# A change to a kernel

A Trainium2 kernel in raw Bass. Each change is traced through the code before it is run; then its result is given, and at the end why.

## The inputs

From the reference program:

~~~python
D_MODEL = 1024
BATCH = 1
SEQ = 256
DEPTH = 1
HEAD_DIM = 128
HEADS_PER_GROUP = 4
ATTN_GROUPS = ((128, 1), (512, 4), (2048, 16))
N_ATTN_GROUPS = len(ATTN_GROUPS)
ATTN_HEADS = HEADS_PER_GROUP * N_ATTN_GROUPS
ATTN_QK_WIDTH = ATTN_HEADS * HEAD_DIM
ATTN_OUT_WIDTH = HEADS_PER_GROUP * HEAD_DIM
BLOCK = 128
ROPE_THETA = 500000.0
ROPE_DIM = HEAD_DIM // 4
SSM_WIDTH = 512
SSM_GROUP = 16
SSM_GROUPS = SSM_WIDTH // SSM_GROUP
SSM_STATE = 64
DT_MIN = 0.001
DT_MAX = 0.1
D_FF = -(-8 * D_MODEL // (3 * 256)) * 256
PLE_DIM = 256
EPS = 1e-6
IN_WIDTH = 3 * ATTN_QK_WIDTH + SSM_WIDTH + 2 * D_MODEL
DEPTH_2 = 2
GRID_W = 64
CTX_LEN = 256
N_MIXERS = 4
Q_BLOCK = 128
ROPE_THETA_2 = 10000.0
NORM_EPS = 1e-6
CONV_WIDTH = 31
CONV_PAD = CONV_WIDTH // 2
GQA_HEADS = 16
GQA_KV_HEADS = 4
GQA_GROUP = GQA_HEADS // GQA_KV_HEADS
GQA_HEAD_DIM = D_MODEL // GQA_HEADS
POOL_WINDOWS = (2, 4, 8, 16)
POOL_GROUP = D_MODEL // len(POOL_WINDOWS)
MLA_HEADS = 16
MLA_NOPE = 64
MLA_V = 64
def setup_inputs(seed=0):
    out = dict(first_inputs(seed))
    for name, value in second_inputs(seed + 1).items():
        if name != "x":
            out[name + "_2"] = value
    return out
def setup_inputs(seed=0):
    import zlib
    import numpy as np
    out = dict(_drawn_inputs(seed))
    spreads = {}
    factors = {'g_mix': 3.822,
     'a_re': 8.0,
     'a_im': 3.353,
     'log_dt': 3.443,
     'b_re': 4.783,
     'b_im': 4.719,
     'c_re': 4.659,
     'c_im': 4.687,
     'ctx_2': 4.027,
     'norm1_g_2': 5.177,
     'conv_b_dw_2': 8.0,
     'conv_ln_g_2': 5.015,
     'conv_ln_b_2': 8.0,
     'gqa_q_norm_2': 8.0,
     'gqa_k_norm_2': 8.0}
    for name, (base, spread) in spreads.items():
        noise = np.random.default_rng([zlib.crc32(name.encode()), seed]).standard_normal(out[name].shape)
        drawn = base * np.exp(spread * noise) if base else spread * noise
        out[name] = __import__('jax').numpy.asarray(drawn.astype(out[name].dtype))
    for name, factor in factors.items():
        out[name] = (out[name] * factor).astype(out[name].dtype)
    return out
~~~

## The kernel

This version passes the check below. Parts that the changes do not touch are left out, as marked.

~~~python
from contextlib import ExitStack
import numpy as np
import concourse.bass as bass
from concourse import mybir
ALU = mybir.AluOpType
ACT = mybir.ActivationFunctionType
F32 = mybir.dt.float32
F32R = mybir.dt.float32r
I32 = mybir.dt.int32
AX_X = mybir.AxisListType.X
P = 128
TR = 8
D = 1024
KD = D // P
T1 = 256
HD = 128
NHG = 4
# ... lines 18 to 36 left out
PHASES = [("in", 28), ("attnproj", 2), ("glu", 4), ("out", 4), ("ffn", 22), ("down", 11), ("ple", 5),
          ("pw1", 8), ("pw2", 4), ("ff1a", 16), ("ff2a", 16), ("qkv", 6), ("wo", 4), ("ff1b", 16), ("ff2b", 16)]
FIRST = {}
_b = 0
for _name, _n in PHASES:
    FIRST[_name] = _b
# ... lines 43 to 46 left out
MODS = 48
HALVES = 48
class Pos:
    def __init__(self, b, l, i=0):
        self.b, self.l, self.q, self.k, self.h = b + 4 * i, l + 4 * i, b // 4 + i, b % 4, l // 2 + 2 * i
        self.least = l
def each_block(eng, phase, body, roll=True):
    b0, n = FIRST[phase], COUNT[phase]
    l = 0
    while l < n:
        if roll and l >= 4 and (b0 + l) % 4 == 0 and n - l >= 8:
            quads = (n - l - 1) // 4
            with eng.Fori(0, quads) as i:
                for k in range(4):
                    body(Pos(b0 + l + k, l + k, i))
            l += 4 * quads
# ... lines 63 to 76 stand in the diff
CW = sum(w for _, w in CONSTS)
def program(nc, I, out):
    ctx = ExitStack()
    with ctx:
        def sb(name, shape, dt=F32):
            return ctx.enter_context(nc.sbuf_tensor(name, shape, dt))
        def sem(name):
            return ctx.enter_context(nc.semaphore(name))
# ... lines 85 to 89 left out
        X = sb("X", [P, 2, KD, T1])
        cst = sb("cst", [P, CW])
        C = {}
# ... lines 93 to 97 left out
        rstd = sb("rstd", [P, 512])
# ... lines 99 to 101 left out
        scc = sb("scc", [P, 46])
        stat = sb("stat", [P, 64])
        A = sb("A", [P, 22016])
        def area(start, n):
            return A[:, start:start + n]
# ... lines 107 to 143 left out
        hid1 = area(0, DFF // P * T1)
        sg1 = area(6144, 1024).rearrange("p (r w) -> p r w", r=2)
        tg1 = area(7168, 1024).rearrange("p (r w) -> p r w", r=2)
        pin = area(8192, 512)
# ... lines 148 to 166 stand in the diff
        gtab = area(17408, 512).rearrange("p (s t) -> p s t", s=2)
        gt1 = area(4608, 1024).rearrange("p (r w) -> p r w", r=2)
# ... lines 169 to 172 left out
        pb = [ctx.enter_context(nc.psum_tensor(f"bank{n}", [P, 512], F32)) for n in range(8)]
        landed = [sem(f"raw_landed{n}") for n in range(RAW)]
        whi_ready = sem("whi_ready")
        wlo_ready = sem("wlo_ready")
        block_done = sem("block_done")
# ... lines 178 to 184 stand in the diff
        mod_ready = sem("mod_ready")
        x_landed = sem("x_landed")
        cst_landed = sem("cst_landed")
        ssm_landed = sem("ssm_landed")
        mask_landed = sem("mask_landed")
# ... lines 190 to 196 stand in the diff
        ctx_summed = sem("ctx_summed")
        ctx_std = sem("ctx_std")
# ... lines 199 to 204 left out
        nlo_ready = sem("nlo_ready")
        evac = {name: sem("evac_" + name) for name, _ in PHASES}
# ... lines 207 to 242 left out
        sig_ready = sem("sig_ready")
# ... lines 244 to 250 left out
        xlo_ready = sem("x_lo_ready")
        plep_ready = sem("plep_ready")
# ... lines 253 to 264 stand in the diff
        cen_ready = sem("centred_ready")
        vsq_ready = sem("var_sq_ready")
        vsum_done = sem("var_sum_done")
        lstd_ready = sem("ln_std_ready")
        lnx_ready = sem("ln_scaled_ready")
        lns_ready = sem("ln_silu_ready")
        lny_ready = sem("ln_silu_product_ready")
        lnhi_ready = sem("ln_hi_ready")
# ... lines 273 to 279 stand in the diff
        gq_n = sem("gq_normed")
        gq_rot = sem("gq_rotated")
# ... lines 282 to 321 left out
        def _(sync):
            def load(phase, p):
                if p.least >= 4 or FIRST[phase] >= 4:
                    sync.wait_ge(wlo_ready, p.b - 3)
                src = source(phase, p)
                dst = raw[:, p.k, :].rearrange("p (c m) -> p c m", c=src.shape[1])
                sync.dma_start(dst, src).then_inc(landed[p.k], 16)
            def load_mod(layer, t):
                ring_, landed_ = (modraw1, modraw1_landed) if layer else (modraw, modraw_landed)
                n = len(landed_)
# ... lines 332 to 339 stand in the diff
                    for l in range(28):
                        load(name, Pos(l, l))
                        if l == 1:
                            sync.dma_start(crw, I["ct"]).then_inc(ssm_landed, 16)
                            sync.dma_start(bl, I["bl"]).then_inc(ssm_landed, 16)
                        if 4 <= l:
                            load_mod(0, 2 * (l - 4))
                            load_mod(0, 2 * (l - 4) + 1)
                        if l == 4:
                            sync.dma_start(msk[:, 0:1152], I["masks"]).then_inc(mask_landed, 16)
                    continue
                if name == "out":
                    sync.wait_ge(s_used, TR)
                    sync.wait_ge(roped, 12)
                    sync.wait_ge(y_done, NTILE)
                    sync.dma_start(X[:, 1, :, :], I["ctx"]).then_inc(ctx_landed, 16)
# ... lines 356 to 376 stand in the diff
            sync.wait_ge(out_stored, 64)
        NU = [4, 4, 4, 8, 8, 8, 4]
# ... lines 379 to 382 left out
        SUM_BANK = [7, 0, 0, 2, 7, 7, 7]
# ... lines 384 to 401 left out
        def sums(pe, r):
            for u in range(NSQ[r]):
                pe.wait_ge(sq_ready, SQBASE[r] + u + 1)
                s = flat(SQ_AT[r], u)
                if NSQ[r] == 4:
                    mm = sum_pair(pe, pb[SUM_BANK[r]][:, 0:256], s, u)
                else:
                    mm = pe.matmul(pb[SUM_BANK[r]][:, :], C["ones"], s, start=(u == 0), stop=(u == 7))
                mm.then_inc(sq_used, 1)
        def std(act, r):
            w = 256 if NSQ[r] == 4 else 512
            act.wait_ge(sq_used, SQBASE[r + 1])
            act.activation(rstd[:, 0:w], pb[SUM_BANK[r]][:, 0:w], ACT.Sqrt, scale=1.0 / D, bias=epsb).then_inc(std_ready, 1)
        def hi_parts(act, r):
            for u in range(NU[r]):
                act.wait_ge(n_ready, NBASE[r] + u + 1)
                act.activation(ahi[:, 512 * u:512 * u + 512], flat(NB_AT[r], u), ACT.Copy).then_inc(nhi_ready, 1)
        def lo_parts(pool, r):
            for u in range(NU[r]):
                pool.wait_ge(nhi_ready, NBASE[r] - 4 * (r > 2) + u + 1)
                pool.tensor_tensor(alo[:, 512 * u:512 * u + 512], flat(NB_AT[r], u),
                                   ahi[:, 512 * u:512 * u + 512].bitcast(F32), ALU.subtract).then_inc(nlo_ready, 1)
        def wait_norm(pe, r, kc=None):
# ... lines 425 to 430 stand in the diff
        ROT_BANK = [0, 1, 0, 5, 4, 7]
        def units_of(l):
            return [e for e in range(6) if UNIT_BLOCK[e] == l]
        @block.scalar
        def _(act):
            chain = [0]
            def link(ins):
                chain[0] += 1
                ins.then_inc(ach, 1)
                act.wait_ge(ach, chain[0])
            def hi(p_b, q, k):
# ... lines 442 to 444 left out
                act.activation(whi[:, k % 2, :], raw[:, kk, :], ACT.Copy).then_inc(whi_ready, 1)
# ... lines 446 to 449 left out
            act.dma_start(cst[:, :], I["consts"]).then_inc(cst_landed, 16)
            act.dma_start(posw[:, 0, :].bitcast(I32), I["pos"]).then_inc(pos_landed, 16)
# ... lines 452 to 490 left out
            def attention_out(n):
                c0 = 2048 + 256 * (n // 2) + 128 * (n % 2)
                act.wait_ge(o_done, n + 1)
                act.activation(ahi[:, c0:c0 + 128], pb[6][:, 0:128], ACT.Copy).then_inc(ohi_ready, 1)
# ... lines 495 to 505 left out
            def yhi(c):
                act.wait_ge(gelu_ready, c + 1)
                act.activation(ahi[:, 3072 + 256 * c:3328 + 256 * c], u_s[:, c, :], ACT.Copy).then_inc(yhi_ready, 1)
            def mod_rows(layer, m):
                n = 6 * layer + m
# ... lines 511 to 518 stand in the diff
                    mod_rows(0, (l - 6) // 4)
                attention_early(l - GATE0)
                ahead(p)
                bank = pb[l % 2][:, :].rearrange("p (a t) -> p a t", a=2)
                act.wait_ge(block_done, p.b + 1)
                if l < Q0:
                    act.activation(u_s[:, 2 * l:2 * l + 2, :], bank, ACT.Copy).then_inc(evac["in"], 1)
                    if l == 1:
                        rotary_sines()
                elif l < K0:
                    act.activation(q_s[:, 2 * (l - Q0):2 * (l - Q0) + 2, :], bank, ACT.Copy).then_inc(evac["in"], 1)
                elif l < V0:
                    act.activation(k_s[:, 2 * (l - K0):2 * (l - K0) + 2, :], bank, ACT.Copy).then_inc(evac["in"], 1)
                elif l < GATE0:
                    if l == V0:
                        act.wait_ge(ct_ready, 1)
                    act.activation(v_s[:, :, 256 * (l - V0):256 * (l - V0) + 256], bank, ACT.Copy)\
                       .then_inc(evac["in"], 1)
# ... lines 537 to 615 left out
            for l in range(5):
# ... lines 617 to 623 left out
                else:
                    act.activation(area(8704 + 512 * (l - 1), 512), pb[3 + l][:, :], ACT.Sigmoid).then_inc(sig_ready, 1)
# ... lines 626 to 630 left out
            squares(act, 2, lambda u: [(evac["ple"], u + 1)])
            std(act, 2)
            last_ahead("ple")
            act.wait_ge(ctx_summed, 4)
            act.activation(rstd[:, 256:512], pb[1][:, 256:512], ACT.Sqrt, scale=1.0 / D, bias=epsb)\
# ... lines 636 to 674 stand in the diff
                    for m in range(2):
# ... lines 676 to 694 stand in the diff
                    act.wait_ge(vsum_done, u - 3)
# ... lines 696 to 702 stand in the diff
                   .then_inc(lns_ready, 1)
                if u >= 1:
                    v = u - 1
                    act.wait_ge(lny_ready, v + 1)
                    act.activation(ahi[:, 512 * v:512 * v + 512], cacc[:, v, :, :].rearrange("p s t -> p (s t)"),
                                   ACT.Copy).then_inc(lnhi_ready, 1)
            act.wait_ge(lny_ready, KD)
            act.activation(ahi[:, 512 * 7:4096], cacc[:, 7, :, :].rearrange("p s t -> p (s t)"),
                           ACT.Copy).then_inc(lnhi_ready, 1)
# ... lines 712 to 715 left out
            def relus(p):
# ... lines 717 to 719 left out
                for m in range(1 if one else 2):
                    if one:
                        n, w = p.l, 32 + p.l
                        par, src = (p.least % 2), pb[p.k]
                        first = p.least < 2
                    else:
                        n, w = p.l * 2 + m, p.l * 2 + m
                        par, src = m, pb[2 * p.k + m]
# ... lines 728 to 766 left out
            def head_std(e):
                n = UNITS[e]
                act.wait_ge(gq_ms, e + 1)
                act.activation(gsq[:, 512 * n:512 * n + 512], pb[MS_BANK[e]][:, :], ACT.Sqrt, scale=1.0 / 64,
                               bias=epsb).then_inc(gq_std, 1)
# ... lines 772 to 831 left out
        def _(dve):
            chain = [0]
            def link(ins):
                chain[0] += 1
                ins.then_inc(dch, 1)
                dve.wait_ge(dch, chain[0])
# ... lines 838 to 1126 left out
                    dve.tensor_tensor(xu, xu, s.rearrange("p (a t) -> p a t", a=2), ALU.add).then_inc(evac["ple"], 1)
# ... lines 1128 to 1133 left out
            def norm_mod(r, layer, shift, g):
# ... lines 1135 to 1138 left out
                for u in range(NU[r]):
                    nb = ring(NB_AT[r], u)
                    if u >= 4:
                        dve.wait_ge(nlo_ready, nb0 + u - 3)
# ... lines 1143 to 1147 left out
                    else:
                        link(dve.tensor_tensor(nb, X[:, 0, 2 * u:2 * u + 2, :],
                                               rstd[:, 0:256].unsqueeze(1).broadcast_to([P, 2, T1]), ALU.mult))
                        for a in range(2):
                            c = 2 * u + a
                            i = dve.tensor_scalar(nb[:, a, :], nb[:, a, :], amul[:, c, 0:1],
                                                  mods[:, layer, 8 * shift + c, 0:1], ALU.mult, ALU.add)
                    i.then_inc(n_ready, 1)
            last_ahead("ple")
            dve.wait_ge(ctx_std, 1)
# ... lines 1158 to 1195 stand in the diff
            dve.wait_ge(lstd_ready, 1)
            link(dve.reciprocal(rstd[:, :], rstd[:, :]))
            for u in range(KD):
                cu = cacc[:, u, :, :].rearrange("p s t -> p (s t)")
                link(dve.tensor_tensor(cu, cu, rstd[:, :], ALU.mult))
                dve.tensor_scalar(cu, cu, C["lng"][:, u:u + 1], C["lnb"][:, u:u + 1], ALU.mult, ALU.add)\
                   .then_inc(lnx_ready, 1)
                if u >= 1:
# ... lines 1204 to 1206 left out
                    dve.tensor_tensor(cv, cv, csq[:, v % 4, :], ALU.mult).then_inc(lny_ready, 1)
            cv = cacc[:, 7, :, :].rearrange("p s t -> p (s t)")
            dve.wait_ge(lns_ready, 8)
            dve.tensor_tensor(cv, cv, csq[:, 3, :], ALU.mult).then_inc(lny_ready, 1)
# ... lines 1211 to 1246 left out
            def head_rotate(e):
                n = UNITS[e]
                x = area(512 * n, 512)
                if n < 4:
                    part = x.rearrange("p (a t) -> p a t", a=2)
# ... lines 1252 to 1254 left out
                else:
                    part, rot = x[:, 0:256], pb[ROT_BANK[e]][:, 0:256]
# ... lines 1257 to 1320 left out
        def _(pool):
            chain = [0]
            def link(ins):
                chain[0] += 1
                ins.then_inc(pch, 1)
                pool.wait_ge(pch, chain[0])
# ... lines 1327 to 1382 left out
            for n in range(8):
                pool.wait_ge(evac["in"], GATE0 + n + 1)
# ... lines 1385 to 1394 left out
            hidden_lo(0, 0, 11, 512, hid1, 2048)
            pool.wait_ge(phi_ready, 1)
# ... lines 1397 to 1416 stand in the diff
                                   ahi[:, 512 * u:512 * u + 512].bitcast(F32), ALU.subtract).then_inc(lnlo_ready, 1)
            lo_parts(pool, 4)
# ... lines 1419 to 1442 left out
        def _(pe):
# ... lines 1444 to 1450 left out
            def feature_block(p, kn, outs, at, t, chunk_wait=None, free=False):
                pe.wait_ge(wlo_ready, p.b + 1)
                (wh, wl), w = tiles(p, kn)
                ms = range(w // P)
                for c, m in ([(c, m) for c in range(kn) for m in ms] if (chunk_wait or free) and t == 512 else
                             [(c, m) for m in ms for c in range(kn)]):
                    if chunk_wait and m == 0:
                        chunk_wait(c)
                    mm = three(outs(m), wh[:, c, P * m:P * m + P], wl[:, c, P * m:P * m + P],
                               ahi[:, at + t * c:at + t * c + t], alo[:, at + t * c:at + t * c + t],
                               c == 0, c == kn - 1)
                    if free and m == ms[-1] and c in (1, 3):
                        mm.then_inc(chunks_free, 1)
                mm.then_inc(block_done, 1)
            def token_block(p, t, na):
                pe.wait_ge(wlo_ready, p.b + 1)
                (wh, wl), _ = tiles(p, KD)
                for a in range(na):
                    for c in range(KD):
                        x0 = t * c + P * a
                        bank = pb[(p.l % 2 if na == 2 else 2 + a // 2)]
                        mm = three(bank[:, 256 * (a % 2):256 * (a % 2) + 256], ahi[:, x0:x0 + P], alo[:, x0:x0 + P],
                                   wh[:, c, :], wl[:, c, :], c == 0, c == KD - 1)
                mm.then_inc(block_done, 1)
            def row_block(p, at, t, last, bank0=0, tile_wait=None):
# ... lines 1476 to 1479 left out
                for c, m in ([(c, m) for m in range(8) for c in range(2)] if last else
# ... lines 1481 to 1484 left out
                    mm = three(o_, wh[:, c, P * m:P * m + P], wl[:, c, P * m:P * m + P],
                               ahi[:, s + t * c:s + t * c + t], alo[:, s + t * c:s + t * c + t],
                               p.least == 0 and c == 0 and m % per == 0, last and c == 1,
                               skip_group_check=True)
# ... lines 1489 to 1507 stand in the diff
                pick = C["ident"].rearrange("p (g w) -> p g w", g=4)[:, :, 0:2]
                for n in range(2):
                    x0 = 256 + 16 * m + 8 * n
                    mm = pe.matmul(pb[7][:, x0:x0 + 8], modrow[layer][:, m % 2, P * n:P * n + P], pick,
                                   start=True, stop=True)
                mm.then_inc(mod_turned, 1)
            pe.wait_ge(cst_landed, 16)
            sums(pe, 0)
            def ssm_bu(j):
                r = 32 * (j % 4)
                if j == 0:
                    pe.wait_ge(ssm_landed, 32)
                    pe.wait_ge(evac["in"], 2)
                if j >= 2:
                    pe.wait_ge(bu_used, j - 1)
                for s in range(2):
                    mm = pe.matmul(half(2 + 2 * (j % 2), s), bl[r:r + 32, j // 4, s, :], u_s[r:r + 32, j // 4, :],
                                   start=True, stop=True)
                mm.then_inc(bu_done, 1)
            def ssm_y(j):
# ... lines 1528 to 1533 left out
                for s in range(2):
                    mm = pe.matmul(pb[6][r:r + 32, 256 * (c % 2):256 * (c % 2) + 256], ct[:, s, j, :],
# ... lines 1536 to 1544 left out
            def scores(n):
# ... lines 1546 to 1550 left out
                for kt in range(1 + qt):
                    for g in range(NG):
                        mm = pe.matmul(pb[4 + kt][:, P * g:P * g + P], q_s[:, NHG * g + h, P * qt:P * qt + P],
                                       k_s[:, NHG * g + h, P * kt:P * kt + P], start=True, stop=True)
                mm.then_inc(s_done, 1)
            def turn_probs(n):
# ... lines 1557 to 1559 left out
                for kt in range(1 + n % 2):
                    for g in range(NG):
                        x0 = 384 * kt + P * g
                        mm = pe.transpose(pb[2 + kt][:, P * g:P * g + P], pr[:, n % 2, x0:x0 + P], C["ident"])
                mm.then_inc(pt_done, 1)
            def weigh(n):
# ... lines 1566 to 1572 left out
                for kt in range(1 + qt):
                    for g in range(NG):
                        mm = pe.matmul(pb[6][:, 0:128], v_s[:, kt, P * (NHG * g + h):P * (NHG * g + h) + P],
# ... lines 1576 to 1626 left out
            def pe_ffn(p):
                if p.least >= 4:
                    pe.wait_ge(evac["ffn"], 2 * p.h - 2)
                feature_block(p, KD, lambda m: half(p.k, m), 0, T1,
                              (lambda c: wait_norm(pe, 1, c)) if p.least == 0 else None)
# ... lines 1632 to 1636 left out
            for l in range(5):
# ... lines 1638 to 1640 left out
                else:
                    feature_block(p, KD, lambda m: half(3 + l, m), 0, T1,
# ... lines 1643 to 1647 left out
                        sum_pair(pe, pb[1][:, 256:512], flat(SQ_AT[3], u), u).then_inc(ctx_summed, 1)
# ... lines 1649 to 1660 stand in the diff
                    t = pieces.pop(0)
                    most -= 1
# ... lines 1663 to 1692 stand in the diff
                p = Pos(FIRST["pw2"] + l, l)
# ... lines 1694 to 1698 left out
                feature_block(p, KD, lambda m: pb[2 * p.k + m][:, :], 0, 512,
                              (lambda c: pe.wait_ge(lnlo_ready, c + 1)) if l == 0 else None)
            pe.wait_ge(evac["pw2"], 8)
            sums(pe, 4)
            def pe_ff1(p, one, r):
                if p.least >= 4:
                    pe.wait_ge(relu_ready, 32 + p.l - 3 if one else 2 * p.l - 6)
                feature_block(p, KD, (lambda m: half(p.k, m)) if one else (lambda m: pb[2 * p.k + m][:, :]), 0,
                              T1 if one else 512, (lambda c: wait_norm(pe, r, c)) if p.least == 0 else None,
                              not one and p.least == 15)
            each_block(pe, "ff1a", lambda p: pe_ff1(p, False, 4))
            def pe_ff2(p, name, n, at, t):
                pe.wait_ge(hlo_ready, n + 1 + p.l)
                row_block(p, at, t, p.least == COUNT[name] - 1, 0 if t == 512 else 4,
                          (lambda m: pe.wait_ge(relu_ready, 25 + m)) if t == 512 and p.least == 0 else None)
# ... lines 1714 to 1731 left out
            for l in range(7):
# ... lines 1733 to 1737 left out
                elif l < 6:
                    pe.wait_ge(wlo_ready, p.b + 1)
                    (wh, wl), _ = tiles(p, KD)
                    for m in range(2):
                        for c in range(KD):
                            mm = three(half(2 + l, m), wh[:, c, P * m:P * m + P], wl[:, c, P * m:P * m + P],
# ... lines 1744 to 1752 left out
            def gscores(h):
# ... lines 1754 to 1765 left out
                for qt in range(2):
                    mm = pe.matmul(pb[2 * (h % 2) + qt][:, :], qg[l0:l0 + 64, c, P * qt:P * qt + P],
# ... lines 1768 to 1830 left out
    return dict(ident=np.eye(P, dtype=f), ones=np.ones((P, P), f), halves=halves, rotg=rot, invf=invf), \
        gtab, np.concatenate(masks, axis=1)
def kernel(**a):
# ... lines 1834 to 1841 left out
        return np.concatenate([chunked(v[0]), chunked(v[1])], axis=1)
    parts = dict(own)
    parts.update(
        gmix=chunked(a["g_mix"][0]), gffn=chunked(a["g_ffn"][0]), gfinal=chunked(a["g_final"]),
        convb=chunked(a["conv_b_dw_2"][0]), lng=chunked(a["conv_ln_g_2"][0]), lnb=chunked(a["conv_ln_b_2"][0]),
# ... lines 1847 to 1858 left out
    for part, (b, c) in enumerate(((a["b_re"], a["c_re"]), (a["b_im"], a["c_im"]))):
        b4 = b[0].reshape(4, 4, 2, 64, 16)
        c4 = c[0].reshape(NTILE, 2, 16, 64)
        for g in range(2):
            bl[:, :, g, :, part, g, :] = b4[:, :, g].transpose(1, 0, 3, 2)
            ct[g, :, part, :, g, :] = c4[:, g].transpose(2, 0, 1)
    bl = np.ascontiguousarray(bl.transpose(0, 2, 3, 1, 4, 5, 6)).reshape(P, 1024)
    ct = ct.reshape(P, 1024)
# ... lines 1867 to 1882 stand in the diff
        sent[f"in_{name}"] = v
        aps[name] = nc.dram_tensor(f"in_{name}", v.shape, mybir.dt.from_np(v.dtype), kind="ExternalInput").ap()
    out = nc.dram_tensor("out_t", (P, KD, T1), F32, kind="ExternalOutput").ap()
# ... lines 1886 to 1889 left out
~~~

## The check

Each version is built for the chip and then run in the instruction-level simulator with its race detector on. The run must end, and the outputs must be finite and agree with the reference within bounds. A version can fail by a data race, a semaphore race, a deadlock, NaN or inf, wrong values, a read of memory that it has not written, or a refusal by the build. The simulator fills memory that was never written with NaN and refuses most reads of bytes that still belong to an earlier tile.

## Change 1, to the kernel above

~~~diff
--- before.py
+++ after.py
@@ -63,14 +63,11 @@
         else:
             body(Pos(b0 + l, l))
             l += 1
-CONV_DVE = [(0, 0, 2), (2, 0, 2), (4, 0, 2), (5, 0, 2), (6, 0, 1)]
-CONV_POOL = [(1, 0, 2), (3, 0, 2), (6, 1, 1)]
-CONV_PE = [7]
 TAPS = 31
-CONV_ORDER = [0, 2, 1, 4, 3, 7, 5, 6]
-MOD_BEFORE = 12
-MOD_EVERY = 4
-MOD_AFTER = 13
+TAP_GROUPS = 8
+PADW = 288
+SHIFTW = 284
+MOD_IN_CONV = [2, 2, 2, 3, 3, 3, 3, 3]
 CONSTS = [("ident", 128), ("ones", 128), ("halves", 128), ("rotg", 128), ("invf", 1),
           ("gmix", 8), ("gffn", 8), ("gfinal", 8), ("convb", 8), ("lng", 8), ("lnb", 8), ("g1", 16), ("g2", 16),
           ("bmod", 96), ("qn", 1), ("kn", 1), ("dskip", 4), ("lr", 16), ("li", 16), ("ldt", 16), ("cc", 16)]
@@ -148,19 +145,18 @@
         plep = area(6144, 2048)
         hid = area(0, 32 * 512)
         rl = area(16384, 1024).rearrange("p (r w) -> p r w", r=2)
-        UPW = T1 + 30
-        upad = area(0, 16 * UPW).rearrange("p (c s t) -> p c s t", c=KD, s=2)
-        cacc = area(16 * UPW, 4096).rearrange("p (c s t) -> p c s t", c=KD, s=2)
-        SB2 = 16 * UPW + 4096
-        wdw = area(SB2, KD * 31).rearrange("p (c j) -> p c j", c=KD)
-        sgc = area(SB2 + 248, 1024).rearrange("p (r w) -> p r w", r=2)
-        ctp = area(SB2 + 248 + 1024, 1024).rearrange("p (r w) -> p r w", r=2)
-        mean_s = area(SB2 + 2296, 512)
-        csq = area(SB2 + 2808, 2048).rearrange("p (r w) -> p r w", r=4)
-        modrow = [t.rearrange("p (r w) -> p r w", r=2) for t in (rstd[:, :], area(SB2 + 4856, 512))]
-        diag = area(14336, 1024).rearrange("p (r w) -> p r w", r=8)
-        assert SB2 + 4856 + 512 <= 14336
-        modraw1 = area(15872, 6144).rearrange("p (r w) -> p r w", r=6)
+        cacc = area(0, 4096).rearrange("p (c s t) -> p c s t", c=KD, s=2)
+        stage = area(4096, 4 * 2 * PADW).rearrange("p (r m s t) -> p r m s t", r=2, m=2, s=2)
+        sgc = area(6400, 1024).rearrange("p (r w) -> p r w", r=2)
+        taps = area(7424, 4096).rearrange("p (r g q w) -> p r g q w", r=4, g=TAP_GROUPS, q=4)
+        shifted = area(11520, 2 * 16 * SHIFTW).rearrange("p (r q m s t) -> p r q m s t", r=2, q=4, m=2, s=2)
+        csq = area(11520, 2048).rearrange("p (r w) -> p r w", r=4)
+        mean_s = area(13568, 512)
+        assert 11520 + 2 * 16 * SHIFTW <= 20608
+        mr1 = sb("modraw1", [P, 3, 1024])
+        mw1 = sb("modrow1", [P, 2, 256])
+        modrow = [rstd[:, :].rearrange("p (r w) -> p r w", r=2), mw1]
+        modraw1 = [mr1[:, 0, :], mr1[:, 1, :], mr1[:, 2, :], area(20608, 1024)]
         qg = area(0, 2048).rearrange("p (c t) -> p c t", c=8)
         kg = area(2048, 1024).rearrange("p (c t) -> p c t", c=2)
         vg = area(3072, 1024).rearrange("p (a w) -> p a w", a=4)
@@ -178,7 +174,7 @@
         bank_done = sem("bank_done")
         chunks_free = sem("chunks_free")
         modraw_landed = [sem(f"modraw_landed{n}") for n in range(2)]
-        modraw1_landed = [sem(f"modraw1_landed{n}") for n in range(6)]
+        modraw1_landed = [sem(f"modraw1_landed{n}") for n in range(4)]
         modraw_used = sem("modraw_used")
         modrow_ready = sem("modrow_ready")
         mod_turned = sem("mod_turned")
@@ -190,7 +186,8 @@
         pos_landed = sem("pos_landed")
         ctx_landed = sem("ctx_landed")
         p_landed = sem("p_landed")
-        dw_landed = sem("dw_landed")
+        taps_landed = [sem(f"taps_landed{n}") for n in range(4)]
+        shifted_landed = [sem(f"shifted_landed{n}") for n in range(2)]
         gtab_landed = sem("gtab_landed")
         out_stored = sem("out_stored")
         ctx_squares = sem("ctx_squares")
@@ -253,12 +250,7 @@
         am_ready = sem("amul_ready")
         pad_ready = sem("pad_ready")
         u_ready = sem("conv_in_ready")
-        cp_ready = sem("conv_product_ready")
-        cp_used = sem("conv_product_used")
-        conv_pool = sem("conv_pool")
-        conv_dve = sem("conv_dve")
-        diag_ready = sem("diag_ready")
-        tap_done = sem("tap_done")
+        conv_done = sem("conv_chunk_done")
         conv_out = sem("conv_out")
         msum_done = sem("mean_done")
         mean_ready = sem("mean_ready")
@@ -273,7 +265,6 @@
         lnlo_ready = sem("ln_lo_ready")
         relu_ready = sem("relu_ready")
         hid_sq = sem("hidden_ready")
-        conv_init = sem("conv_init")
         gq_sq = sem("gq_squares")
         gq_ms = sem("gq_sums")
         gq_std = sem("gq_std")
@@ -332,8 +323,15 @@
                 if t >= n:
                     sync.wait_ge(modraw_used, layer * HALVES + t - n + 1)
                 m, c = divmod(t, KD)
-                sync.dma_start(ring_[:, t % n, :], I["w_mod"][layer][P * c:P * c + P, D * m:D * m + D])\
-                    .then_inc(landed_[t % n], 16)
+                dst = ring_[t % n] if layer else ring_[:, t % n, :]
+                sync.dma_start(dst, I["w_mod"][layer][P * c:P * c + P, D * m:D * m + D]).then_inc(landed_[t % n], 16)
+            def load_taps(c):
+                if c == 0:
+                    sync.wait_ge(evac["ple"], 4)
+                    sync.wait_ge(nlo_ready, 16)
+                if c >= 4:
+                    sync.wait_ge(conv_done, c - 3)
+                sync.dma_start(area(7424 + 1024 * (c % 4), 1024), I["w_dw"][c]).then_inc(taps_landed[c % 4], 16)
             sync.dma_start(X[:, 0, :, :], I["x"]).then_inc(x_landed, 16)
             for name, _ in PHASES:
                 if name == "in":
@@ -356,21 +354,36 @@
                     sync.wait_ge(o_done, TR)
                     sync.dma_start(pin, I["p"]).then_inc(p_landed, 16)
                 if name == "pw1":
-                    for l in range(8):
+                    for l in range(6):
                         load(name, Pos(FIRST[name] + l, l))
                         if l == 4:
-                            sync.wait_ge(nlo_ready, 16)
-                        if l >= 4:
-                            load_mod(1, l - 4)
-                    load_mod(1, 4)
-                    load_mod(1, 5)
-                else:
-                    each_block(sync, name, lambda p: load(name, p))
+                            load_taps(0)
+                            load_taps(1)
+                            for t in range(3):
+                                load_mod(1, t)
+                    t = 3
+                    for l in range(6, 8):
+                        load_mod(1, t)
+                        load_mod(1, t + 1)
+                        t += 2
+                        load(name, Pos(FIRST[name] + l, l))
+                    for l in range(2):
+                        load("pw2", Pos(FIRST["pw2"] + l, l))
+                    for c in range(2, KD):
+                        load_taps(c)
+                        for _ in range(MOD_IN_CONV[c]):
+                            load_mod(1, t)
+                            t += 1
+                    continue
                 if name == "pw2":
-                    for t in range(6, HALVES):
+                    for l in range(2, 4):
+                        load(name, Pos(FIRST[name] + l, l))
+                    for t in range(t, HALVES):
                         load_mod(1, t)
                     sync.wait_ge(modraw_used, 2 * HALVES)
                     sync.dma_start(gtab, I["gtab"]).then_inc(gtab_landed, 16)
+                    continue
+                each_block(sync, name, lambda p: load(name, p))
             for u in range(4):
                 sync.wait_ge(evac["ff2b"], 2 * (u + 1))
                 sync.dma_start(out[:, 2 * u:2 * u + 2, :], X[:, 0, 2 * u:2 * u + 2, :]).then_inc(out_stored, 16)
@@ -425,6 +438,10 @@
             n = NU[r] if kc is None else (kc // 2 + 1 if NU[r] == 4 else kc + 1)
             pe.wait_ge(nlo_ready, NBASE[r] - 4 * (r > 2) + n)
         epsb = stat[:, 60:61]
+        def pw1_bank(l):
+            return 4 * (l // 2 % 2) + 2 * (l % 2) if l < 6 else 2 * (l % 2)
+        def half(bank, m):
+            return pb[bank][:, 256 * m:256 * m + 256]
         UNITS = [4, 5, 0, 1, 2, 3]
         UNIT_BLOCK = [0, 0, 2, 3, 4, 5]
         MS_BANK = [0, 1, 2, 3, 2, 3]
@@ -511,8 +528,8 @@
                 act.wait_ge(modraw_used, HALVES * layer + KD * (m + 1))
                 if m >= 2:
                     act.wait_ge(mod_turned, n - 1)
-                bank = pb[2 + m % 2] if layer else pb[7]
-                act.activation(modrow[layer][:, m % 2, :], bank[:, 0:256], ACT.Copy).then_inc(modrow_ready, 1)
+                sums_ = pb[3 if m % 2 else 6][:, 0:256] if layer else pb[7][:, 0:256]
+                act.activation(modrow[layer][:, m % 2, :], sums_, ACT.Copy).then_inc(modrow_ready, 1)
             for l in range(28):
                 p = Pos(l, l)
                 if l % 4 == 2 and l > 2:
@@ -636,39 +653,26 @@
                .then_inc(ctx_std, 1)
             squares(act, 3, lambda u: [(n_ready, NBASE[2] + u + 1)])
             std(act, 3)
-            act.dma_start(wdw, I["w_dw"]).then_inc(dw_landed, 16)
             hi_parts(act, 3)
             ph[0] = "pw1"
-            taps = [(i, j) for i in range(len(CONV_POOL)) for j in range(TAPS)]
-            def diagonal(i):
-                if i >= 8:
-                    act.wait_ge(tap_done, i - 7)
-                act.activation(diag[:, i % 8, :], C["ident"], ACT.Copy,
-                               scale=wdw[:, CONV_PE[i // TAPS], i % TAPS:i % TAPS + 1]).then_inc(diag_ready, 1)
-            def convolved(n):
-                c = CONV_PE[n]
-                act.wait_ge(tap_done, TAPS * (n + 1))
-                act.activation(cacc[:, c, :, :], pb[n][:, :].rearrange("p (s t) -> p s t", s=2), ACT.Identity,
+            def shift_copies(h):
+                act.wait_ge(u_ready, 2 * h + 2)
+                if h >= 2:
+                    act.wait_ge(conv_done, 2 * h - 2)
+                for j in range(4):
+                    for q in range(4):
+                        act.dma_start(shifted[32 * j:32 * j + 32, h % 2, q, :, :, :],
+                                      stage[32 * q:32 * q + 32, h % 2, :, :, j:j + SHIFTW])\
+                           .then_inc(shifted_landed[h % 2], 16)
+            def convolved(c):
+                act.wait_ge(conv_done, c + 1)
+                act.activation(cacc[:, c, :, :], pb[4 + c % 2][:, :].rearrange("p (s t) -> p s t", s=2), ACT.Identity,
                                bias=C["convb"][:, c:c + 1]).then_inc(conv_out, 1)
-            def products(p, most):
-                while taps and most > 0 and (p is None or CONV_POOL[taps[0][0]][0] // 2 * 2 + 1 < p.l):
-                    i, j = taps.pop(0)
-                    c, s, ns = CONV_POOL[i]
-                    most -= 1
-                    src = upad[:, c, s:s + ns, j:j + T1]
-                    if j == 0:
-                        act.wait_ge(dw_landed, 16)
-                        act.wait_ge(pad_ready, 1)
-                        act.wait_ge(u_ready, c + 1)
-                        act.activation(cacc[:, c, s:s + ns, :], src, ACT.Identity, bias=C["convb"][:, c:c + 1],
-                                       scale=wdw[:, c, 0:1]).then_inc(conv_init, 1)
-                        continue
-                    n = (TAPS - 1) * i + j - 1
-                    if n >= 2:
-                        act.wait_ge(cp_used, n - 1)
-                    act.activation(ctp[:, n % 2, 0:T1 * ns].rearrange("p (s t) -> p s t", s=ns), src, ACT.Copy,
-                                   scale=wdw[:, c, j:j + 1]).then_inc(cp_ready, 1)
             def act_pw1(p):
+                h = p.least // 2
+                if p.least == 7:
+                    convolved(0)
+                    convolved(1)
                 ahead(p)
                 if p.least % 2:
                     act.wait_ge(block_done, p.b + 1)
@@ -676,19 +680,15 @@
                         n = p.l - 1 + m
                         if n >= 2:
                             act.wait_ge(u_ready, n - 1)
-                        act.activation(sgc[:, m, :], pb[2 * p.k + m][:, :], ACT.Sigmoid).then_inc(sig_ready, 1)
-                products(p, 7)
+                        act.activation(sgc[:, m, :], pb[pw1_bank(p.least) + m][:, :], ACT.Sigmoid).then_inc(sig_ready, 1)
+                    shift_copies(h)
             each_block(act, "pw1", act_pw1, roll=False)
             mod_rows(1, 0)
-            for i in range(len(CONV_PE) * TAPS):
-                diagonal(i)
-                products(None, 1)
-            products(None, 6)
-            convolved(0)
-            for m in range(1, 4):
-                products(None, 5)
-                mod_rows(1, m)
-            products(None, 1000)
+            for c in range(2, KD):
+                convolved(c)
+                if c == 4:
+                    mod_rows(1, 1)
+            mod_rows(1, 2)
             for u in range(KD):
                 act.wait_ge(cen_ready, u + 1)
                 if u >= 4:
@@ -696,7 +696,8 @@
                 act.activation(csq[:, u % 4, :], cacc[:, u, :, :].rearrange("p s t -> p (s t)"), ACT.Square)\
                    .then_inc(vsq_ready, 1)
             act.wait_ge(vsum_done, KD)
-            act.activation(rstd[:, :], pb[6][:, :], ACT.Sqrt, scale=1.0 / D, bias=epsb).then_inc(lstd_ready, 1)
+            act.activation(rstd[:, :], pb[1][:, :], ACT.Sqrt, scale=1.0 / D, bias=epsb).then_inc(lstd_ready, 1)
+            mod_rows(1, 3)
             for u in range(KD):
                 act.wait_ge(lnx_ready, u + 1)
                 act.activation(csq[:, u % 4, :], cacc[:, u, :, :].rearrange("p s t -> p (s t)"), ACT.Sigmoid)\
@@ -1158,38 +1159,24 @@
             link(dve.reciprocal(rstd[:, 256:512], rstd[:, 256:512]))
             norm_mod(3, 0, 0, C["g1"][:, 0:8])
             ph[0] = "pw1"
-            taps = [(i, j) for i in range(len(CONV_DVE)) for j in range(TAPS)]
-            def convolve(p, most):
-                while taps and most > 0 and (p is None or CONV_DVE[taps[0][0]][0] // 2 * 2 + 1 <= p.l):
-                    i, j = taps.pop(0)
-                    c, s, ns = CONV_DVE[i]
-                    most -= 1
-                    src, acc = upad[:, c, s:s + ns, j:j + T1], cacc[:, c, s:s + ns, :]
-                    if j == 0:
-                        dve.wait_ge(dw_landed, 16)
-                        dve.wait_ge(pad_ready, 1)
-                        dve.wait_ge(u_ready, c + 1)
-                        link(dve.tensor_scalar(acc, src, wdw[:, c, 0:1], C["convb"][:, c:c + 1], ALU.mult, ALU.add))
-                    elif j < 30:
-                        link(dve.scalar_tensor_tensor(acc, src, wdw[:, c, j:j + 1], acc, ALU.mult, ALU.add))
-                    else:
-                        dve.scalar_tensor_tensor(acc, src, wdw[:, c, j:j + 1], acc, ALU.mult, ALU.add)\
-                           .then_inc(conv_dve, 1)
             def dve_pw1(p):
                 if p.least % 2:
+                    h = p.least // 2
+                    if p.least == 1:
+                        dve.wait_ge(pad_ready, 1)
+                    if h >= 2:
+                        dve.wait_ge(shifted_landed[h % 2], 256)
                     for m in range(2):
                         c = p.l - 1 + m
                         dve.wait_ge(sig_ready, 15 + c + 1)
-                        dve.tensor_tensor(upad[:, c, :, 15:15 + T1],
+                        dve.tensor_tensor(stage[:, h % 2, m, :, 15:15 + T1],
                                           sgc[:, m, :].rearrange("p (s t) -> p s t", s=2),
-                                          pb[2 * ((p.k + 3) % 4) + m][:, :].rearrange("p (s t) -> p s t", s=2),
+                                          pb[pw1_bank(p.least - 1) + m][:, :].rearrange("p (s t) -> p s t", s=2),
                                           ALU.mult).then_inc(u_ready, 1)
                 ahead(p)
-                convolve(p, 10)
             each_block(dve, "pw1", dve_pw1, roll=False)
-            convolve(None, 1000)
             dve.wait_ge(msum_done, 1)
-            link(dve.tensor_scalar(mean_s, pb[6][:, :], 1.0 / D, None, ALU.mult))
+            link(dve.tensor_scalar(mean_s, pb[0][:, :], 1.0 / D, None, ALU.mult))
             for u in range(KD):
                 cu = cacc[:, u, :, :].rearrange("p s t -> p (s t)")
                 dve.tensor_tensor(cu, cu, mean_s, ALU.subtract).then_inc(cen_ready, 1)
@@ -1397,20 +1384,11 @@
             pool.tensor_tensor(alo[:, 3584:4096], pin, ahi[:, 3584:4096].bitcast(F32), ALU.subtract)\
                 .then_inc(plo_ready, 1)
             pool.wait_ge(evac["ple"], 4)
-            pool.memset(upad[:, :, :, 0:15], 0.0)
-            pool.memset(upad[:, :, :, 15 + T1:UPW], 0.0).then_inc(pad_ready, 1)
+            for r in range(2):
+                pool.memset(stage[:, r, :, :, 0:15], 0.0)
+                i = pool.memset(stage[:, r, :, :, 15 + T1:PADW], 0.0)
+            i.then_inc(pad_ready, 1)
             lo_parts(pool, 3)
-            for i, (c, s, ns) in enumerate(CONV_POOL):
-                acc = cacc[:, c, s:s + ns, :]
-                pool.wait_ge(conv_init, i + 1)
-                for j in range(1, 31):
-                    n = 30 * i + j - 1
-                    pool.wait_ge(cp_ready, n + 1)
-                    if j > 1:
-                        pool.wait_ge(cp_used, n)
-                    pool.tensor_tensor(acc, acc, ctp[:, n % 2, 0:T1 * ns].rearrange("p (s t) -> p s t", s=ns),
-                                       ALU.add)\
-                        .then_inc(cp_used, 1)
             for u in range(KD):
                 pool.wait_ge(lnhi_ready, u + 1)
                 pool.tensor_tensor(alo[:, 512 * u:512 * u + 512], cacc[:, u, :, :].rearrange("p s t -> p (s t)"),
@@ -1489,19 +1467,18 @@
                     if last and c == 1 and m % per == per - 1 and m < 7:
                         mm.then_inc(bank_done, 1)
                 mm.then_inc(block_done, 1)
-            def half(bank, m):
-                return pb[bank][:, 256 * m:256 * m + 256]
             def mod_piece(layer, t):
                 m, c = divmod(t, KD)
-                bank = pb[2 + m % 2] if layer else pb[7]
+                sums_ = pb[3 if m % 2 else 6][:, 0:256] if layer else pb[7][:, 0:256]
                 ring_, landed_ = (modraw1, modraw1_landed) if layer else (modraw, modraw_landed)
                 r, k = divmod(t, len(landed_))
+                w = ring_[k] if layer else ring_[:, k, :]
                 if c == 0 and m >= 1 + layer:
                     pe.wait_ge(modrow_ready, 6 * layer + m - layer)
                 pe.wait_ge(landed_[k], 16 * (r + 1))
                 for n in range(4):
-                    mm = pe.matmul(bank[32 * n:32 * n + 32, 0:256], scc[:, 2 * c:2 * c + 32],
-                                   ring_[:, k, 256 * n:256 * n + 256], start=(c == 0), stop=(c == KD - 1))
+                    mm = pe.matmul(sums_[32 * n:32 * n + 32, :], scc[:, 2 * c:2 * c + 32],
+                                   w[:, 256 * n:256 * n + 256], start=(c == 0), stop=(c == KD - 1))
                 mm.then_inc(modraw_used, 1)
             def mod_turn(layer, m):
                 pe.wait_ge(modrow_ready, 6 * layer + m + 1)
@@ -1649,12 +1626,6 @@
             sums(pe, 2)
             pe.wait_ge(std_ready, 3)
             sums(pe, 3)
-            for l in range(8):
-                p = Pos(FIRST["pw1"] + l, l)
-                if l >= 4:
-                    pe.wait_ge(u_ready, 2 * ((l - 4) // 2 + 1))
-                feature_block(p, KD, lambda m: pb[2 * p.k + m][:, :], 0, 512,
-                              (lambda c: wait_norm(pe, 3, c)) if l == 0 else None)
             pieces = list(range(HALVES))
             def mod_pieces(most):
                 while pieces and most > 0:
@@ -1663,30 +1634,49 @@
                     mod_piece(1, t)
                     if t % KD == 5 and KD < t < 5 * KD:
                         mod_turn(1, t // KD - 1)
-            mod_pieces(MOD_BEFORE)
+            def pw1_block(l):
+                p = Pos(FIRST["pw1"] + l, l)
+                if l >= 4:
+                    pe.wait_ge(u_ready, 6 if l >= 6 else 2)
+                feature_block(p, KD, lambda m: pb[pw1_bank(l) + m][:, :], 0, 512,
+                              (lambda c: wait_norm(pe, 3, c)) if l == 0 else None)
+            def convolve(c):
+                r, m = c // 2 % 2, c % 2
+                pe.wait_ge(taps_landed[c % 4], 16 * (c // 4 + 1))
+                if m == 0:
+                    pe.wait_ge(shifted_landed[r], 256 * (c // 4 + 1))
+                if c == 0:
+                    pe.wait_ge(u_ready, 4)
+                if c >= 2:
+                    pe.wait_ge(conv_out, c - 1)
+                for g in range(TAP_GROUPS):
+                    for q in range(4):
+                        mm = pe.matmul(pb[4 + c % 2][32 * q:32 * q + 32, :], taps[:, c % 4, g, q, :],
+                                       shifted[:, r, q, m, :, 4 * g:4 * g + T1], start=(g == 0),
+                                       stop=(g == TAP_GROUPS - 1))
+                mm.then_inc(conv_done, 1)
+            def channel_sum(c):
+                pe.wait_ge(conv_out, c + 1)
+                return pe.matmul(pb[0][:, :], C["ones"], cacc[:, c, :, :], start=(c == 0), stop=(c == KD - 1))
+            for l in range(6):
+                pw1_block(l)
+            for c in range(2):
+                convolve(c)
+                mod_pieces(MOD_IN_CONV[c])
+            for l in range(6, 8):
+                pw1_block(l)
             pe.wait_ge(u_ready, KD)
-            for i in range(len(CONV_PE) * TAPS):
-                n, j = divmod(i, TAPS)
-                pe.wait_ge(diag_ready, i + 1)
-                pe.matmul(pb[n][:, :], diag[:, i % 8, :], upad[:, CONV_PE[n], :, j:j + T1],
-                          start=(j == 0), stop=(j == TAPS - 1)).then_inc(tap_done, 1)
-                if i % MOD_EVERY == MOD_EVERY - 1:
-                    mod_pieces(1)
-            mod_pieces(MOD_AFTER)
-            for i, c in enumerate(CONV_ORDER):
-                for n, part in enumerate(CONV_DVE):
-                    if part[0] == c:
-                        pe.wait_ge(conv_dve, n + 1)
-                for n, part in enumerate(CONV_POOL):
-                    if part[0] == c:
-                        pe.wait_ge(cp_used, (TAPS - 1) * (n + 1))
-                if c in CONV_PE:
-                    pe.wait_ge(conv_out, CONV_PE.index(c) + 1)
-                mm = pe.matmul(pb[6][:, :], C["ones"], cacc[:, c, :, :], start=(i == 0), stop=(i == KD - 1))
-            mm.then_inc(msum_done, 1)
+            for c in range(2, KD):
+                convolve(c)
+                mod_pieces(MOD_IN_CONV[c])
+                channel_sum(c - 2)
+            mod_pieces(4)
+            channel_sum(6)
+            channel_sum(7).then_inc(msum_done, 1)
+            mod_pieces(4)
             for u in range(KD):
                 pe.wait_ge(vsq_ready, u + 1)
-                pe.matmul(pb[6][:, :], C["ones"], csq[:, u % 4, :], start=(u == 0), stop=(u == KD - 1))\
+                pe.matmul(pb[1][:, :], C["ones"], csq[:, u % 4, :], start=(u == 0), stop=(u == KD - 1))\
                   .then_inc(vsum_done, 1)
             mod_pieces(HALVES)
             for l in range(4):
@@ -1867,16 +1857,23 @@
     wq = a["gqa_w_qkv_2"][0]
     wqkv = np.concatenate([wq[:, :D].reshape(D, 2, 2, 4, 64).transpose(0, 1, 3, 2, 4).reshape(D, D), wq[:, D:]], axis=1)
     wo = a["gqa_w_o_2"][0].reshape(2, 2, 4, 64, D).transpose(0, 2, 1, 3, 4).reshape(D, D)
+    w_taps = np.zeros((TAP_GROUPS * 4, D), f)
+    w_taps[:TAPS] = a["conv_w_dw_2"][0]
+    w_taps = w_taps.reshape(TAP_GROUPS, 4, KD, 4, 32)
+    tap_blocks = np.zeros((KD, 4, 32, TAP_GROUPS, 4, 32), f)
+    for ch in range(32):
+        tap_blocks[:, :, ch, :, :, ch] = w_taps[..., ch].transpose(2, 1, 0, 3)
+    tap_blocks = tap_blocks.reshape(KD, P, 1024)
     arrays = dict(
         x=tokens(a["x"][0]), ctx=tokens(a["ctx_2"][0]), p=tokens(a["p"][0, 0]).reshape(P, 512), consts=consts,
         bl=bl, ct=ct, pos=np.broadcast_to(a["positions"], (32, T1)), gtab=gtab, masks=masks,
-        w_dw=a["conv_w_dw_2"][0].T.reshape(KD, P, 31).transpose(1, 0, 2),
+        w_dw=tap_blocks,
         w_in=a["w_in"][0], w_attn_proj=a["w_attn_proj"][0], w_glu_a=a["w_glu_a"][0], w_glu_b=a["w_glu_b"][0],
         w_out=a["w_out"][0], w_ffn_gate=a["w_ffn_gate"][0], w_ffn_up=a["w_ffn_up"][0],
         w_ffn_down=a["w_ffn_down"][0], w_ple_gate=a["w_ple_gate"][0], w_ple_proj=a["w_ple_proj"][0],
         pw1=a["conv_w_pw1_2"][0], pw2=a["conv_w_pw2_2"][0], w_qkv=wqkv, w_o=wo,
         w_mod=a["w_mod_2"], w_ff1=a["w_ff1_2"], w_ff2=a["w_ff2_2"])
-    nc = bacc.Bacc("TRN2", target_bir_lowering=False, num_devices=1)
+    nc = bacc.Bacc("TRN2", target_bir_lowering=False, num_devices=1, dynamic_dma_scratch_size=1024)
     aps, sent = {}, {}
     for name, v in arrays.items():
         v = np.ascontiguousarray(v)
~~~

### Trace

1. Hunks in order.
   - Constants: the DVE/Pool tap split goes. TAP_GROUPS=8, PADW=288, SHIFTW=284 and MOD_IN_CONV are added.
   - Layout of A: cacc 0..4096, stage 4096..6400, sgc 6400..7424, taps 7424..11520, shifted 11520..20608. csq and mean_s lie over shifted. New mr1 and mw1; modraw1[3] at 20608..21632.
   - Semaphores: taps_landed[4], shifted_landed[2], conv_done; modraw1_landed goes from 6 to 4.
   - Sync: load_taps, and a new order of the pw1, pw2 and mod loads.
   - Helpers: pw1_bank, and half moved outward.
   - ACT: mod_rows banks 6/3, shift_copies, convolved, std from bank 1.
   - DVE: writes stage, mean from bank 0. Pool: pads of stage, tap adds removed.
   - PE: convolve, channel_sum, new interleave.
   - Host: tap_blocks, DMA scratch 1024.

2. Are the sizes right? stage is 2\*2\*2\*288 = 2304 words, 4096+2304=6400. shifted is 2\*4\*2\*2\*284 = 9088, ending at 20608. taps is 4\*8\*4\*32 = 4096. modraw1[3] ends at 21632, below 22016. SBUF gains 12 KiB for mr1 and 2 KiB for mw1, while the scratch argument drops to 1024. The full total stands in left-out lines. New semaphores number 7; 8 single ones and 2 ring ones go.

3. Does the tap arithmetic hold? Partition 32j+ch of shifted[..,q,..] holds stage[32q+ch] from column j. The matmul reads 4g..4g+255, so output t sees stage column t+4g+j with tap 4g+j. The last column is 255+28+3=286, inside 288; the slice j=3 ends at 287. Data sits at 15..270, and both pads are memset. Tap 31 is a zero row over finite data. On the host, `w_taps[..., ch].transpose(2, 1, 0, 3)` gives (KD, j, g, q), matching `tap_blocks[:, :, ch, :, :, ch]`. Shapes and values agree.

4. Are the matmul operands legal? lhsT is [128,32], rhs is [128,2,256], and the output is 32 partitions at 0/32/64/96, one 2 KiB bank. Four groups with start at g==0 are open in one bank, each in its own quadrant. The Trainium skill's PSUM page makes the cleared zone bank × written quadrants, so none clears another. The DMAs step partitions only in dim 0.

5. Stage reuse. DVE h=2 overwrites stage[0] after `dve.wait_ge(shifted_landed[h % 2], 256)`: 16 copies of 16 each. Could an early part of batch 2 meet that wait? ACT batch h=2 first waits u_ready 6, which DVE gives after its wait, and conv_done 2, which PE gives after convolve(0) waited for 256. Only the full count is used, as the DMA page requires. h=3 waits conv_done 4, so convolve(2) and (3) have finished with slot 1. PE c=4 and c=6 wait for 512.

6. Who orders the pads before the first copy? Pool memsets and gives pad_ready; DVE waits at least==1; u_ready carries that to ACT. Closed.

7. PSUM banks. pw1_bank gives 0,2,4,6,0,2,0,2. Blocks 4 and 5 wait u_ready 2 (banks 0..3 read); 6 and 7 wait u_ready 6. convolve(0) enters bank 4 after u_ready 4, when blocks 2 and 3 have been read. From c=2, conv_out c-1 shows that convolved(c-2) has read the bank. Mod m=0 goes to bank 6, free after u_ready 4; m=1 goes to bank 3 from t=8, after u_ready 8. channel_sum uses bank 0 and the variance bank 1, both after u_ready 8. m=2 waits modrow_ready 7. pw2 block 0 enters banks 0/1 only after lnlo_ready 1, which follows the mean and lstd reads.

8. Can the sync queue starve PE? load_mod(3) and (4) stand before pw1 load 6; load 4 needs piece 0 used, which comes after convolve(0). That needs blocks 0..5, taps 0 and shifted 0, all issued earlier. load_mod(6) needs piece 2, after convolve(1). ACT block 5's copies wait conv_done 2, which PE reaches with no help from block 6. Middle: load_taps(5) follows load_mod(14), needing piece 10, used after convolve(4). Last: load_taps(7) follows load_mod(20), needing piece 16; PE uses 15..17 after convolve(6). No cycle here.

9. Can ACT's block 7 lock? It takes convolved(0) and (1) before the wait for block 7, so conv_out is 2. Its shift_copies(3) needs conv_done 4; PE runs convolve(2) and (3) with conv_out 1 and 2, and pieces 4,5, already loaded. How far `ahead` looks is left out; one or two blocks both clear, since block 6 and 7 loads need only pieces 0 and 2.

10. mod_rows against convolved. mod_rows(1,0) needs piece 7, used after convolve(3). mod_rows(1,1), after convolved(4), needs piece 15, used after convolve(6), which itself needs conv_out 5, given by convolved(4). convolve(7) needs conv_out 6, after that row. mod_rows(1,2) needs piece 23 of the run 21..24, and turn 0 was at t=13. mod_rows(1,3) needs t=31 in the final run, reached after turn 2 with modrow_ready 9. t=40 needs modrow_ready 10. All counts are met.

11. Reuse inside A. load_taps(0) waits evac ple 4 and nlo_ready 16 (12-4+8, end of round 3), covering taps over pin, plep and the sigmoid area. Copies to shifted follow pw1 block 1, after PE's norm waits. modraw1[3] follows nlo_ready 16 too, by sync's own wait in load_taps(0). csq and mean_s are written after msum_done, hence after every shifted read. gtab waits for modraw_used 96. cacc at 0 is written from conv_done on.

12. One open place: Pool memsets stage pads in 4096..6400 with only `pool.wait_ge(evac["ple"], 4)`. The old pads reached 4576. Whether SQ_AT[2], SQ_AT[3] or a norm buffer lies in 4576..6400 is in left-out lines, so no fault can be shown.

13. Weighed: the riskiest new access is the reuse of shifted and stage across DMA, DVE and PE, closed by `act.wait_ge(conv_done, 2 * h - 2)` and the 256/512 waits. The interleave of sync, PE and ACT shows no cycle and the arithmetic is exact. The remaining doubt is the hidden placement of the square buffers and the SBUF total. The forecast is that this version passes.

Verdict before the run: it passes the check (chance of passing: 80 in 100).

### Result

The version passed the check. It also gave the right result on a Trainium2 chip.

## Why change 1 passed

A near version failed with a data race:

~~~text
PsumBankConflict: PSUM bank conflict (core 0): Activation READ(bank6) and the earlier PE WRITE(bank6) both use PSUM bank 6, partitions 0-31, and nothing orders them: the earlier instruction is PE instruction #4622 and engine Activation is only synchronized with PE instructions through #4621.
Prior Instruction I-9451 :  PE Matmult wait:S[modraw1_landed0]>=48 out=[dt.float32@bank6_set+256:[[512, 32], [1, 256]]] in=[dt.float32@modraw1_set:[[3072, 128], [1, 256]], dt.float32@scc_set:[[46, 128], [1, 32]]] start_tensor_calc=True stop_tensor_calc=False tile_size=(128, 32) tile_position=(0, 0) 
[cut]
~~~

From that version to this one:

~~~diff
--- before.py
+++ after.py
@@ -529,5 +529,5 @@
                 if m >= 2:
                     act.wait_ge(mod_turned, n - 1)
-                sums_ = half(6, m % 2) if layer else pb[7][:, 0:256]
+                sums_ = pb[3 if m % 2 else 6][:, 0:256] if layer else pb[7][:, 0:256]
                 act.activation(modrow[layer][:, m % 2, :], sums_, ACT.Copy).then_inc(modrow_ready, 1)
             for l in range(28):
@@ -690,5 +690,4 @@
                     mod_rows(1, 1)
             mod_rows(1, 2)
-            mod_rows(1, 3)
             for u in range(KD):
                 act.wait_ge(cen_ready, u + 1)
@@ -699,4 +698,5 @@
             act.wait_ge(vsum_done, KD)
             act.activation(rstd[:, :], pb[1][:, :], ACT.Sqrt, scale=1.0 / D, bias=epsb).then_inc(lstd_ready, 1)
+            mod_rows(1, 3)
             for u in range(KD):
                 act.wait_ge(lnx_ready, u + 1)
@@ -1470,5 +1470,5 @@
             def mod_piece(layer, t):
                 m, c = divmod(t, KD)
-                sums_ = half(6, m % 2) if layer else pb[7][:, 0:256]
+                sums_ = pb[3 if m % 2 else 6][:, 0:256] if layer else pb[7][:, 0:256]
                 ring_, landed_ = (modraw1, modraw1_landed) if layer else (modraw, modraw_landed)
                 r, k = divmod(t, len(landed_))
~~~

The easiest place to break is the modulation sums of layer 1, which PE accumulates while ACT copies finished rows out. In `mod_piece` the guard `if c == 0 and m >= 1 + layer:` gives m=1 no wait. After piece 7, PE may start piece 8 while `mod_rows(1, 0)` still reads row 0.

`pb[3 if m % 2 else 6]` keeps the two in different banks. Bank 6 is written again only at t=16, behind modrow_ready 7. Bank 3 is written again at t=24, behind modrow_ready 8.

The near version used `half(6, m % 2)`. Its message names a PE write at bank 6 +256, with `modraw1_landed0` >= 48 and start True. That is slot 0, third round, t=8. The ACT read is not printed in full; it is likely `mod_rows(1, 0)`. Disjoint columns do not help: the message and the Trainium skill's PSUM page both decide by bank and partitions.

The near version also had `mod_rows(1, 3)` before the squares. It needs piece 31, but PE has used only pieces 0 to 28 when it waits for `vsq_ready`. By the code that is a deadlock, not run because the race came first. Here the row stands after the `Sqrt` from bank 1, when PE is free to run its last pieces.

The trace in hindsight. Steps 7 and 10 decided it: m=1 in bank 3, m=2 behind modrow_ready 7, and piece 31 in PE's final run before `mod_rows(1, 3)`. Recounted: pieces 0 to 20 in the convolutions, 21 to 24 and 25 to 28 after them, turn 0 at t=13, and nlo_ready 12-4+8=16.

Step 7 did not say that t=8 has no wait on `modrow_ready`, so it left unstated why bank 3 matters. Step 13 named the `shifted` and `stage` reuse as the main risk instead. Step 2 (space total), step 9 (`ahead`) and step 12 (pad memsets against hidden buffers) rested on left-out lines. The simulator pass settles these for the check, and the chip run gave the right result too.

To carry over. When accumulations are interleaved with copies by another engine, check each start of a new sum for a wait that covers the previous copy, directly or through another engine; where nothing orders the two, they must lie in different PSUM banks (or quadrants), not merely in different columns. When such a copy stands among other waits, count whether its last piece is issued before the producer waits on the copying engine.
